# A change to a kernel

A Trainium2 kernel in raw Bass. Each change is traced through the code before it is run; then its result is given, and at the end why.

## The inputs

From the reference program:

~~~python
D_MODEL = 1024
BATCH = 1
SEQ = 256
DEPTH = 1
HEAD_DIM = 64
N_HEADS_A = 8
N_KV_A = 2
GQA_GROUP = N_HEADS_A // N_KV_A
N_HEADS_B = 8
WIDTH_A = N_HEADS_A * HEAD_DIM
WIDTH_B = N_HEADS_B * HEAD_DIM
KV_WIDTH_A = N_KV_A * HEAD_DIM
IN_WIDTH = WIDTH_A + 2 * KV_WIDTH_A + 3 * WIDTH_B
D_FF = 2816
CONV_WIDTH = 3
GRID_W = 64
ROPE_THETA = 10000.0
ROPE_AXIS_DIM = HEAD_DIM // 2
Q_BLOCK = 128
DIL_BLOCK = 64
DILATED_PATTERNS = ((128, 1), (512, 4), (2048, 16))
NORM_EPS = 1e-6
NEG_INF = -1e30
DEPTH_2 = 2
CTX_LEN = 256
ATT_HEADS = 8
ATT_HEAD_DIM = 64
ATT_QK_DIM = ATT_HEADS * 2 * ATT_HEAD_DIM
ATT_V_DIM = ATT_HEADS * 2 * ATT_HEAD_DIM
ROPE_BASE = 10000.0
ROPE_PAIRS = ATT_HEAD_DIM // 4
SSD_D_INNER = 2 * D_MODEL
SSD_HEAD_DIM = 64
SSD_HEADS = SSD_D_INNER // SSD_HEAD_DIM
SSD_GROUPS = 8
SSD_STATE = 128
SSD_CONV = 5
SSD_CHUNK = 128
SSD_CONV_DIM = SSD_D_INNER + 2 * SSD_GROUPS * SSD_STATE
D_FF_2 = 4 * D_MODEL
N_BRANCH = 2
N_MOD = 6
_drawn_inputs = setup_inputs
def setup_inputs(seed=0):
    out = dict(first_inputs(seed))
    for name, value in second_inputs(seed + 1).items():
        if name != "x":
            out[name + "_2"] = value
    return out
def setup_inputs(seed=0):
    import zlib
    import numpy as np
    out = dict(_drawn_inputs(seed))
    spreads = {}
    factors = {'conv_b': 4.52,
     'norm_mix_g_2': 4.553,
     'conv_b_2': 8.0,
     'ssd_d_2': 8.0,
     'ssd_norm_g_2': 7.683,
     'lambda_q1_2': 4.79,
     'lambda_k1_2': 8.0,
     'lambda_q2_2': 8.0,
     'lambda_k2_2': 8.0,
     'attn_subln_g_2': 8.0}
    for name, (base, spread) in spreads.items():
        noise = np.random.default_rng([zlib.crc32(name.encode()), seed]).standard_normal(out[name].shape)
        drawn = base * np.exp(spread * noise) if base else spread * noise
        out[name] = __import__('jax').numpy.asarray(drawn.astype(out[name].dtype))
    for name, factor in factors.items():
        out[name] = (out[name] * factor).astype(out[name].dtype)
    return out
~~~

## The kernel

This version passes the check below. Parts that the changes do not touch are left out, as marked.

~~~python
from contextlib import ExitStack, contextmanager
import numpy as np
import concourse.bass as bass
from concourse import mybir
F32 = mybir.dt.float32
F32R = mybir.dt.float32r
ALU = mybir.AluOpType
ACT = mybir.ActivationFunctionType
AX = mybir.AxisListType
P = 128
SEQ = 256
T = 2 * SEQ
D = 1024
KT = D // P
LT = SEQ // P
TT = T // P
HD = 64
HEADS = 8
D_FF = 2816
FFT = D_FF // P
EPS = 1e-6
LAYERS = 2
SSD_IN = 2048
GROUPS = 8
# ... lines 25 to 28 left out
HIDT = HID // P
YT = SSD_IN // P
N_MOD = 48
SLOTS = 4
SLAB = 2048
# ... lines 34 to 36 left out
    ident = (i == j).astype(np.float32)
    heads = (i // HD == j // HD).astype(np.float32)
    ones = np.ones((P, P), np.float32)
# ... lines 40 to 57 left out
    cols = [ident, heads, ones, turn(16), turn(32),
            (i > j), (i < j), (i <= j), (i >= j),
            np.cos(ang1), np.sin(ang1), np.cos(ang2), np.sin(ang2)]
# ... lines 61 to 69 left out
    def skip(self, sem, k=1):
        self.n[sem.name] = self.n.get(sem.name, 0) + k
# ... lines 72 to 76 left out
    def made(self, sem, k=1):
        self.skip(sem, k)
        return sem, k
    def need(self, sem, k=1):
        self.skip(sem, k)
        return sem, self.value(sem)
# ... lines 83 to 96 left out
def two_blocks(nc, a, const, out):
    with ExitStack() as ctx:
# ... lines 99 to 102 left out
        PS = ctx.enter_context(nc.psum_tensor("PS", [P, 8, 512], F32))
        n_const = const.shape[1]
        K = sb("constants", [P, n_const])
        AT, n_work = {}, 0
        with ExitStack() as plain:
# ... lines 108 to 112 left out
            xT = work("xT", KT, T)
            hT = work("hT", KT, T)
# ... lines 115 to 120 left out
        R = ctx.enter_context(nc.sbuf_tensor("rounded", [P, n_work], F32R))
# ... lines 122 to 129 left out
        ident, heads, ones, turn1, turn2, t_gt, t_lt, t_le, t_ge = (
# ... lines 131 to 137 left out
        rows, pieces = {}, []
# ... lines 139 to 162 left out
        V = sb("V", [P, n_rows])
# ... lines 164 to 175 left out
        mod = sb("mod", [P, N_MOD, 2])
# ... lines 177 to 180 left out
        hgate = sb("hgate", [P, KT, 2])
        eps = sb("eps", [P, 1])
        spare = sb("spare", [P, 1])
        stat = sb("stat", [P, 256])
# ... lines 185 to 198 left out
        dve_freed = sem("dve_freed")
        turned = sem("turned")
        turned_freed = sem("turned_freed")
        fence = sem("fence")
        act_step = sem("act_step")
# ... lines 204 to 209 stand in the diff
            sem, ("head_sq", "head_ms", "head_rms", "head_normed", "rot_ready", "rot_done"))
        s_ready, max_ready, p_ready, a_ready, t_ready, at_ready, o_ready, o_done = map(
            sem, ("s_ready", "max_ready", "p_ready", "a_ready", "t_ready", "at_ready", "o_ready", "o_done"))
        y_squared, y_summed, tok_rms, tok_scaled = map(sem, ("y_squared", "y_summed", "tok_rms", "tok_scaled"))
        conv_mid, taps_done, gate_act = map(sem, ("conv_mid", "taps_done", "gate_act"))
        dt_abs, dt_exp, dt_one, dt_ln, dta_ready, dec_ready, dec_exp = map(
            sem, ("dt_abs", "dt_exp", "dt_one", "dt_ln", "dta_ready", "dec_ready", "dec_exp"))
        conv_tanh, chan_ready, z_tanh = map(sem, ("conv_tanh", "chan_ready", "z_tanh"))
        dta_rounded, dta_split = map(sem, ("dta_rounded", "dta_split"))
        tok_turned, tok_ready, cb_ready, cb_masked, seg_in, seg_ready, e_ready, dtu_ready, m_ready = map(
# ... lines 220 to 225 left out
        hi_ready = sem("hi_ready")
# ... lines 227 to 230 left out
        relu_ready, squared = map(sem, ("relu_ready", "squared"))
        gated, out_ready, stored = map(sem, ("gated", "out_ready", "stored"))
# ... lines 233 to 239 left out
        def aside(buf, cols):
# ... lines 241 to 271 left out
        x_back = [view(big2, KT * T, KT, T), view(big2, KT * T, KT, SEQ)]
        y_diag = view(K, 9 * P, TT, P)
# ... lines 274 to 277 left out
        gate_at = [slabs_at("big2"), [AT["big1"] + 2 * SLAB, AT["big1"] + 3 * SLAB] + slabs_at("big2")]
        mlp_at = [slabs_at("mid_o"), slabs_at("mid_a") + [AT["mid_o"] + SLAB, AT["mid_o"]]]
        first_mlp = [[AT["big1"] + 2 * SLAB, AT["big1"] + 3 * SLAB], mlp_at[1][0:2]]
        out_sq = [view(big1, 0, KT, T), view(mid_v, SLAB, KT, SEQ)]
        h_hi, h_lo = view(R, AT["mid_o"], KT, T), view(R, AT["big2"] + KT * T, KT, T)
# ... lines 283 to 485 left out
        def _(pe):
# ... lines 487 to 528 left out
            def split_weights(hi_at, lo_at, kt, width, k, place=None):
                s, n = slab[0] % SLOTS, splits[0]
                hi_at = hi_at if place is None else [place]
# ... lines 532 to 536 left out
            def to_features(n, rhs, cols, freed, kt=KT, width=256, halves=1, loads=1, body=None,
                            rest=None, hi_at=None, lo_at=None, after=None, row_ready=None, first_at=(None, None), aside=4):
                ring_begin(freed)
                per_slab = width // P
                body = body or SLOTS * halves
                def work(j, i):
# ... lines 543 to 547 left out
                    half = j % halves
# ... lines 549 to 593 left out
            def to_tokens(n, width, n_tok, freed, parts=None, hi_at=None, after=None):
                ring_begin(freed)
                def work(j, i):
# ... lines 597 to 601 left out
                    for t in range(n_tok):
                        b = tile[0] % 4
                        ring_wait(freed)
                        for k in range(KT):
                            for n_pass, (x, w) in enumerate(passes):
                                mm = pe.matmul(PS[:, b, 0:width], x[:, k, t * P:(t + 1) * P], w[:, k, :],
# ... lines 608 to 611 left out
                        if after:
                            after(j * n_tok + t)
                bodies(n, SLOTS, work, [(tile_ready, SLOTS * n_tok), (freed, SLOTS * n_tok)]
                       + [(q, 16) for q in slot_loaded] + [(split_ready, SLOTS)] * (parts is not None))
# ... lines 616 to 624 stand in the diff
                    if k >= first and half == halves - 1:
                        for done in range(0 if k == first else k - 1, k):
                            mean_square(done, sq, cols)
                return after
            def rows(n=1):
                return lambda: pe.wait_ge(*c.need(lo_ready, n))
# ... lines 631 to 655 left out
            pe.wait_ge(*c.need(scaled, KT))
# ... lines 657 to 693 left out
            def turn_weights(u, n, src=None):
                if src is None:
                    src = amat[:, u % 2, :]
# ... lines 697 to 738 left out
            to_features(4, lambda k: mix1[:, k, :], SEQ, dve_freed, after=one_behind(hT, SEQ))
            mean_square(KT - 1, hT, SEQ)
            c.skip(scaled, KT)
            to_features(FFT, lambda k: hm_hi[1][:, k, :], SEQ, dve_freed, loads=2, body=FFT, row_ready=rows(), aside=2,
                        rest=lambda k: hm_lo[:, k, 0:SEQ], hi_at=up_at, lo_at=up_rest_at)
            splits[0] = 0
# ... lines 745 to 751 stand in the diff
                in_parts = dict(rest=lambda k: h_lo[:, k, 0:q_cols], hi_at=mix_at[l])
                hi = lambda k: h_hi[:, k, 0:q_cols]
                to_features(4, hi, q_cols, act_freed, row_ready=rows(), first_at=first_q[l], **in_parts)
                to_features(4, lambda k: h_hi[:, k, :], T, act_freed, rest=lambda k: h_lo[:, k, :], hi_at=mix_at[l])
                def rotate(n):
                    src = qT[l] if n < KT else kT
                    if n >= 4:
                        pe.wait_ge(*c.need(rot_done))
                    pe.matmul(PS[:, 4 + n % 4, 0:SEQ], turn2, src[:, n % KT, 0:SEQ], start=True, stop=True)\
                        .then_inc(*c.made(rot_ready))
                to_tokens(4, 256, TT, act_freed, parts=(h_hi, h_lo), hi_at=mix_at[l], after=rotate)
                to_features(4, hi, q_cols, act_freed, **in_parts)
# ... lines 764 to 818 left out
                to_features(4, lambda k: att_hi[l][:, k, :], q_cols, dve_freed, rest=lambda k: att_lo[l][:, k, :],
                            hi_at=mix_at[l], after=decay_sums)
# ... lines 821 to 827 left out
                def product(n, parts=range(2)):
# ... lines 829 to 837 left out
                    width = P if q < 2 else 256
# ... lines 839 to 946 left out
                def skip_gate(j, rows=range(KT)):
                    s, b = (s0 + j) % SLOTS, j % 3
                    if rows[0] == 0:
# ... lines 950 to 953 left out
                        elif freed_before[j]:
                            pe.wait_ge(*c.need(dve_freed, freed_before[j]))
# ... lines 956 to 989 left out
                def turn_scaled(f):
# ... lines 991 to 993 left out
                    for t in range(ny):
                        mm = pe.matmul(PS[:, b, t * P:(t + 1) * P], yg[:, t, f * P:(f + 1) * P], y_diag[:, t, :],
# ... lines 996 to 999 left out
                for f in range(YT):
                    turn_scaled(f)
                skip_gate(6)
                skip_gate(7)
                turn_end()
                pe.wait_ge(*c.need(act_freed, 3))
                to_features(KT, lambda k: y_hi[l][:, k, :], q_cols, dve_freed, kt=YT, width=P,
# ... lines 1007 to 1014 stand in the diff
                hid_parts = dict(rest=lambda k: hid_lo[l][:, k, :], hi_at=mlp_at[l])
                h_of, hid_of = lambda k: hm_hi[l][:, k, :], lambda k: hid_hi[l][:, k, :]
# ... lines 1017 to 1024 stand in the diff
                                after=one_behind(hT, SEQ, 2))
            mean_square(KT - 1, hT, SEQ)
            turn_begin()
            for b in range(2):
                pe.wait_ge(*c.need(scaled, 4))
                for t in range(LT):
                    turn([hT[:, 4 * b + k, t * P:(t + 1) * P] for k in range(4)])
        @block.scalar
        def _(act):
            c = Counts(act)
            tile, bank4, fences = [0], [0], [0]
            for n, p0, m, src in pieces:
                act.dma_start(vstage[p0:p0 + m, n, :], src).then_inc(vec_loaded, 16)
            for name in ("qa_norm_g", "qb_norm_g", "ka_norm_g", "kb_norm_g"):
                r = rows[name]
# ... lines 1040 to 1045 left out
                act.wait_ge(fence, 4 * fences[0])
            def norm(cols):
                for k in range(KT):
                    act.activation(hT[:, k, 0:cols], xT[:, k, 0:cols], ACT.Square).then_inc(*c.made(squares))
# ... lines 1050 to 1057 stand in the diff
                    act.activation(spare[:, 0:1], eps[:, 0:1], ACT.Sqrt)
                act.activation(sq[:, k, 0:cols], xT[:, k, 0:cols], ACT.Square).then_inc(*c.made(squares))
            def round_first(slabs, n, at):
                act.wait_ge(*slab_loaded[slabs[n]])
                act.activation(view(R, at[n], SLAB), ring[:, slabs[n] % SLOTS, :], ACT.Copy).then_inc(*c.made(round_ready))
            def unload(dst, cols, func=ACT.Copy, scale=1.0):
# ... lines 1064 to 1066 left out
                act.activation(dst, PS[:, b:b + 1, 0:cols], func, scale=scale).then_inc(*c.made(act_freed))
            def unloads(n, dst, cols, func=ACT.Copy, scale=1.0):
# ... lines 1069 to 1084 left out
            def turned_to(dst, n, gain=None, freed=turned_freed):
# ... lines 1086 to 1090 left out
                else:
                    act.activation(dst, PS[:, b, 0:n], ACT.Copy, scale=gain).then_inc(*c.made(freed))
# ... lines 1093 to 1102 left out
            for e, name in enumerate(("c_2", "c_ctx_2")):
                act.activation(craw[:, :, e], V[:, rows[name]:rows[name] + KT], ACT.Copy).then_inc(*c.made(act_step))
            act.wait_ge(*c.sofar(act_step))
            act.activation(ctan[:, :, :], craw[:, :, :], ACT.Tanh, scale=0.5).then_inc(*c.made(cond_tanh))
# ... lines 1107 to 1115 left out
            def head_roots(n):
                act.wait_ge(*c.need(head_ms))
                act.activation(sq1[:, 2 * n:2 * n + 2, :], PS[:, 4 + n % 4, :].rearrange("p (a b) -> p a b", a=2), ACT.Sqrt,
                               scale=1.0 / HD, bias=eps[:, 0:1]).then_inc(*c.made(head_rms))
# ... lines 1120 to 1134 left out
            def exp1(u):
# ... lines 1136 to 1138 left out
                for e in range(2):
                    src = PS[:, 2 * (u % 2) + e, 0:SEQ] if UNITS1[u][0] == "A" else atmp[:, u % 2, e * SEQ:(e + 1) * SEQ]
                    ins = act.activation(prob[:, u % 2, e * SEQ:(e + 1) * SEQ], src, ACT.Exp,
                                         bias=stat[:, 2 * u + e:2 * u + e + 1], accum_out=stat[:, 64 + 2 * u + e:65 + 2 * u + e])
# ... lines 1143 to 1158 left out
            for t in range(LT):
                for e in range(2):
                    act.activation(junk[:, 0:512], o1[:, t, e * 512:(e + 1) * 512], ACT.Square,
                                   accum_out=stat[:, 128 + 2 * t + e:129 + 2 * t + e]).then_inc(*c.made(act_step))
# ... lines 1163 to 1176 left out
            for k in range(KT):
                act.wait_ge(*c.need(scaled))
                act.activation(hm_hi[1][:, k, :], PS[:, 5 + k % 3, 0:SEQ], ACT.Copy).then_inc(*c.made(hi_ready))
# ... lines 1180 to 1182 left out
            def taps(j):
                for e in range(2):
                    b = (tile0 + 2 * j + e) % 4
                    act.wait_ge(*c.need(tile_ready))
                    act.activation(cv1[:, j % 2, e, :], PS[:, b, 0:SEQ], ACT.Identity, scale=col("conv_w", 44 + 22 * e + j),
                                   bias=col("conv_b", 22 * e + j)).then_inc(*c.made(conv_mid))
# ... lines 1189 to 1202 left out
            for l in range(LAYERS):
                halves = 2 if l == 0 else 1
                q_cols = halves * SEQ
# ... lines 1206 to 1209 left out
                if l == 0:
                    square_of_tile(6, hT, T)
                    round_first(slabs, 0, first_q[l])
                    square_of_tile(7, hT, T)
                    root(T)
                    round_first(slabs, 1, first_q[l])
                else:
                    for k in range(KT):
                        if k >= KT - 2:
                            round_first(slabs, k - KT + 2, first_q[l])
                        square_of_tile(k, hT, T)
                    root(T)
                    round_slab(slabs, 2, mix_at[l])
# ... lines 1223 to 1234 stand in the diff
                if l == 0:
                    unloads(KT, lambda j: qT[l][:, bass.ds(j, 1), :], T, scale=HD ** -0.5)
                    unloads(KT, lambda j: kT[:, bass.ds(j, 1), :], T)
                    with c.loop(4, [(tile_ready, 4), (act_freed, 4)]) as i:
                        for t in range(TT):
                            unload(v2[:, t:t + 1, bass.ds(i * 256, 256)], 256)
                    unloads(KT, lambda j: merged[l][:, bass.ds(j, 1), :], T, ACT.Tanh, 0.5)
                else:
                    for j in range(KT):
                        unload(qT[l][:, j:j + 1, :], SEQ, scale=HD ** -0.5)
# ... lines 1245 to 1257 left out
                act.dma_start(aside(x_aside, q_cols), xT[:, :, 0:q_cols]).then_inc(*c.made(put_aside, 16))
                units = units2(l)
                def exp2(u):
# ... lines 1261 to 1265 left out
                    for e in range(2):
                        act.activation(prob[:, u % 2, e * T:e * T + nk], PS[:, 2 * (u % 2) + e, 0:nk], ACT.Exp,
                                       bias=stat[:, 2 * u + e:2 * u + e + 1],
                                       accum_out=stat[:, 64 + 2 * u + e:65 + 2 * u + e]).then_inc(*c.made(p_ready))
                def sum_squares(u):
                    h, t = units[u]
                    act.wait_ge(*c.need(o_done))
                    act.wait_ge(*c.sofar(act_step))
                    act.activation(rms[:, 0:P], o2[:, t, h * P:(h + 1) * P], ACT.Square,
                                   accum_out=stat[:, 192 + t * HEADS + h:193 + t * HEADS + h]).then_inc(*c.made(act_step))
# ... lines 1276 to 1286 left out
                act.activation(stat[:, 224:224 + ny * HEADS], stat[:, 192:192 + ny * HEADS], ACT.Sqrt, scale=1.0 / P,
                               bias=eps[:, 0:1]).then_inc(*c.made(tok_rms))
# ... lines 1289 to 1336 left out
                def middle(g, p, j):
# ... lines 1338 to 1340 left out
                    act.activation(chans[l][p][:, j, 0:cols], PS[:, j % 3, 0:cols], ACT.Identity, scale=V[:, bass.ds(g * st + (cw + 64 + off), 1)],
                                   bias=V[:, bass.ds(g * st + (cb + off), 1)]).then_inc(*c.made(conv_mid))
# ... lines 1343 to 1349 left out
                def gate_of_z(p, b):
                    act.wait_ge(*c.need(tile_ready))
                    act.activation(sz[p][:, 2 * b:2 * b + 2, :], PS[:, (4 + b) % 3, :].rearrange("p (t n) -> p t n", t=2), ACT.Tanh,
                                   scale=0.5).then_inc(*c.made(z_tanh))
# ... lines 1354 to 1492 left out
                act.dma_start(x_back[l], aside(x_aside, q_cols)).then_inc(*c.made(taken_back, 16))
# ... lines 1494 to 1497 left out
                act.dma_start(back[l], aside(merged_aside, q_cols)).then_inc(*c.made(taken_back, 16))
                passed(KT)
                for k in range(KT):
# ... lines 1501 to 1503 left out
                    act.activation(merged_hi[l][:, k, :], back[l][:, k, :], ACT.Copy).then_inc(*c.made(hi_ready))
                passed(KT)
                c.skip(dve_freed, KT)
                s0 = first_slab["mlp", l]
                slabs = range(s0, s0 + HIDT)
                for k in range(KT):
                    square_of_tile(k, out_sq[l], q_cols)
                    if k in (3, 5):
                        round_first(slabs, k // 2 - 1, first_mlp[l])
                root(q_cols)
# ... lines 1514 to 1522 stand in the diff
                        round_first(slabs, 3, [None, None, *mlp_at[l]])
                c.skip(lo_ready, 3 * KT + halves * KT)
                def square(n):
# ... lines 1526 to 1528 left out
                    act.activation(PS[:, b, 0:q_cols], PS[:, b, 0:q_cols], ACT.Square).then_inc(*c.made(squared))
                    act.wait_ge(*c.sofar(squared))
                    act.activation(hid_hi[l][:, n:n + 1, :], PS[:, b:b + 1, 0:q_cols], ACT.Copy).then_inc(*c.made(hi_ready))
                if l == 0:
                    for half in range(2):
# ... lines 1534 to 1540 left out
                else:
# ... lines 1542 to 1550 left out
                    for n in range(3 + HIDT // 2, HIDT):
                        round_slab(slabs, n, mlp_at[l])
                        k, half = divmod(n - HIDT // 2 - 5, 2)
# ... lines 1554 to 1569 left out
        def _(dve):
# ... lines 1571 to 1576 left out
            def settle(sem=None):
                dve.wait_ge(*c.sofar(sem or dve_step))
            def step(ins):
                return ins.then_inc(*c.made(dve_step))
            def bc(ap, n, axis=2):
                return ap.unsqueeze(2).broadcast_to([P, ap.shape[1], n])
            def bc_mid(ap, n):
                return ap.unsqueeze(1).broadcast_to([P, n, ap.shape[1]])
# ... lines 1585 to 1592 stand in the diff
                        dve.wait_ge(*taken[k - 3])
                    for e in range(-(-cols // SEQ)):
                        r = slice(e * SEQ, (e + 1) * SEQ)
# ... lines 1596 to 1603 stand in the diff
            def passed(n):
                c.skip(tile_ready, n)
                tile[0] += n
            def next_tile():
                b = tile[0] % 4
# ... lines 1609 to 1614 stand in the diff
                bank4[0] += 1
                dve.wait_ge(*c.need(hi_ready))
                dve.scalar_tensor_tensor(out=lo, in0=PS[:, b, 0:n], scalar=gain, in1=hi, op0=ALU.mult, op1=ALU.subtract)\
                    .then_inc(*c.made(turned_freed))
            def rest_of(lo, x, hi):
                dve.wait_ge(*c.need(hi_ready))
# ... lines 1621 to 1639 left out
            dve.memset(eps[:, :], EPS).then_inc(*c.made(vec_ready))
            dve.wait_ge(small_loaded, 16 * 9 * LAYERS)
            for l in range(LAYERS):
                for n in range(2):
# ... lines 1644 to 1646 left out
                    ins = dve.reduce_sum(lam_s[:, 2 * l + n:2 * l + n + 1], pr, AX.X)
                    if l == LAYERS - 1 and n == 1:
                        ins.then_inc(*c.made(lam_sum))
# ... lines 1650 to 1686 left out
            for n in range(3):
                dve.wait_ge(*c.need(rot_ready))
                t2 = rot1[:, n, :].rearrange("p (a b) -> p a b", a=2)
                src = raw1[:, 2 * n:2 * n + 2, :]
# ... lines 1691 to 1697 left out
            def max1(u):
                kind, hp, q = UNITS1[u]
                dve.wait_ge(*c.need(s_ready))
                if kind == "A":
                    src = PS[:, 2 * (u % 2):2 * (u % 2) + 2, 0:SEQ]
                else:
# ... lines 1704 to 1710 left out
                    src = atmp[:, u % 2, :].rearrange("p (a b) -> p a b", a=2)
                dve.tensor_reduce(stat[:, 2 * u:2 * u + 2], src, AX.X, ALU.max, negate=True).then_inc(*c.made(max_ready))
            def weights1(u):
# ... lines 1714 to 1717 left out
                src = prob[:, u % 2, 0:T]
# ... lines 1719 to 1722 left out
                else:
                    for e in range(2):
                        r = slice(e * SEQ, (e + 1) * SEQ)
                        ins = dve.scalar_tensor_tensor(out=dst[:, r], in0=src[:, r], scalar=1.0, in1=times_seen[q],
                                                       op0=ALU.mult, op1=ALU.mult, accum_out=rs[:, e:e + 1])
                        if e:
                            ins.then_inc(*c.made(a_ready))
                    settle(a_ready)
                    step(dve.reciprocal(stat[:, 160 + 2 * u:162 + 2 * u], rs))
            def out1(u):
# ... lines 1733 to 1735 left out
                dve.tensor_tensor(o1[:, q, c0:c0 + 2 * HD].rearrange("p (a b) -> p a b", a=2),
                                  PS[:, 7, 0:2 * HD].rearrange("p (a b) -> p a b", a=2),
                                  bc(stat[:, 160 + 2 * u:162 + 2 * u], HD), ALU.mult).then_inc(*c.made(o_done))
# ... lines 1739 to 1755 left out
            for t in range(LT):
                for e in range(2):
                    h = o1[:, t, e * 512:(e + 1) * 512]
                    dve.tensor_scalar(h, h, stat[:, 144 + 2 * t + e:145 + 2 * t + e], None, ALU.mult).then_inc(*c.made(tok_scaled))
            for k in range(KT):
                b = next_tile()
                dve.tensor_tensor(xT[:, k, 0:SEQ], xT[:, k, 0:SEQ], PS[:, b, 0:SEQ], ALU.add).then_inc(*c.made(dve_freed))
# ... lines 1763 to 1765 left out
            for j in range(FFT):
                for e in range(2):
# ... lines 1768 to 1774 left out
                    dve.scalar_tensor_tensor(out=cv[:, 0:SEQ - 1], in0=PS[:, b, 1:SEQ], scalar=col("conv_w", 88 + 22 * e + j),
                                             in1=cv[:, 0:SEQ - 1], op0=ALU.mult, op1=ALU.add).then_inc(*c.made(taps_done))
# ... lines 1777 to 1781 left out
                dve.tensor_tensor(PS[:, bv, 0:SEQ], PS[:, bg, 0:SEQ], cv1[:, j % 2, 1, :], ALU.mult).then_inc(*c.made(dve_freed))
                settle()
                settle(dve_freed)
                dve.tensor_tensor(ffn_lo[:, n, :], PS[:, bv:bv + 1, 0:SEQ], ffn_hi[:, n, :], ALU.subtract)\
                    .then_inc(*c.made(dve_freed))
            tile[0] += 2 * FFT
            def mods_of_mix(l):
                part_of_mods(l, 0, 2 * EARLY)
                gain_of_norm(l, amix, 8, "norm_mix_g_2")
                dve.tensor_scalar(hgate[:, :, :], mod[:, 16:24, :], 0.5, None, ALU.mult).then_inc(*c.made(mods_ready))
                settle(mods_ready)
            mods_of_mix(0)
            for k in range(KT):
                b = next_tile()
                dve.tensor_tensor(xT[:, k, 0:SEQ], xT[:, k, 0:SEQ], PS[:, b, 0:SEQ], ALU.add).then_inc(*c.made(dve_freed))
            for l in range(LAYERS):
                halves = 2 if l == 0 else 1
# ... lines 1799 to 1807 stand in the diff
                norm(lambda k, e: amix[:, k, e:e + 1], T, rest_of_mix)
                passed(8 + 8)
                for n in range(2 * KT):
                    h = (qT[l] if n < KT else kT)[:, n % KT, 0:SEQ]
# ... lines 1812 to 1817 left out
                    dve.tensor_tensor(h, h, rot2[:, n % 2, :], ALU.add).then_inc(*c.made(rot_done))
# ... lines 1819 to 1827 left out
                def weights2(u):
# ... lines 1829 to 1838 left out
                    dve.scalar_tensor_tensor(out=amat[:, u % 2, 0:nk], in0=prob[:, u % 2, T:T + nk], scalar=r1,
                                             in1=prob[:, u % 2, 0:nk], op0=ALU.mult, op1=ALU.add).then_inc(*c.made(a_ready))
# ... lines 1841 to 1869 left out
                for t in range(TT):
                    b = next_tile()
                    dve.tensor_tensor(dtx[0][:, t, :], PS[:, b, 0:64], head_in[:, l, 0:64], ALU.add).then_inc(*c.made(dve_freed))
# ... lines 1873 to 1877 left out
                dve.tensor_scalar(dtx[3][:, :, :], dtx[2][:, :, :], 1.0, None, ALU.add).then_inc(*c.made(dt_one))
# ... lines 1879 to 1915 left out
                def taps(g, p, j):
# ... lines 1917 to 1922 left out
                    for n, d in enumerate((-2, -1, 1, 2)):
                        to, fr = slice(max(0, -d), SEQ - max(0, d)), slice(max(0, d), SEQ - max(0, -d))
                        ins = dve.scalar_tensor_tensor(out=cv[:, :, to], in0=u[:, :, fr],
# ... lines 1926 to 1959 left out
                def starts(g):
# ... lines 1961 to 1964 left out
                    for n in range(1, 3):
                        settle()
                        for d, order in enumerate((F_STATES, B_STATES)):
                            for r in range(GH):
                                e, m = 128 + 32 * d + g * GH + r, slice(r * HD, (r + 1) * HD)
                                ins = dve.scalar_tensor_tensor(out=hin[:, 3 * d + n, m], in0=hin[:, 3 * d + n - 1, m],
# ... lines 1971 to 2048 left out
                for t in range(ny):
                    dve.tensor_scalar(y_diag[:, t, :], ident, stat[:, 192 + t:193 + t], None, ALU.mult).then_inc(*c.made(tok_scaled))
# ... lines 2051 to 2055 left out
                settle(dve_freed)
                for k in range(KT):
                    b = next_tile()
                    g = gs[:, k, 0:q_cols]
                    m = back[l][:, k, :]
                    dve.scalar_tensor_tensor(out=g, in0=g, scalar=1.0, in1=PS[:, b, 0:q_cols], op0=ALU.add, op1=ALU.mult)\
                        .then_inc(*c.made(dve_freed))
                    settle(dve_freed)
                    dve.tensor_tensor(m, m, g, ALU.add).then_inc(*c.made(gated))
# ... lines 2065 to 2071 stand in the diff
                            r = slice(e * SEQ, (e + 1) * SEQ)
                            ins = dve.scalar_tensor_tensor(out=xT[:, k, r], in0=PS[:, b, r], scalar=gate_of(k, e), in1=src[:, k, r],
# ... lines 2074 to 2084 stand in the diff
                norm(lambda k, e: amlp[:, k, e:e + 1], q_cols, rest_of_mlp)
                def relu_of():
                    b = next_tile()
                    h = PS[:, b, 0:q_cols]
                    dve.tensor_scalar(h, h, 0.0, None, ALU.max).then_inc(*c.made(relu_ready))
                    return b
                def rest_of_hidden(n, b):
                    dve.wait_ge(*c.need(hi_ready))
                    dve.tensor_tensor(hid_lo[l][:, n, :], PS[:, b, 0:q_cols], hid_hi[l][:, n, :], ALU.subtract)\
# ... lines 2094 to 2100 left out
                        b0 = b1
                    rest_of_hidden(n_tiles - 1, b0)
                if l == 0:
                    for half in range(2):
# ... lines 2105 to 2111 stand in the diff
                    add_gated(lambda k, e: mod[:, 40 + k, e:e + 1])
            norm(lambda k, e: col("final_norm_g_2", k), SEQ)
        @block.gpsimd
        def _(pool):
# ... lines 2116 to 2136 left out
            def rest_in_place(s, hi_at, lo_at, size):
                raw, hi, lo = ring[:, s, :], view(R, hi_at, size), view(R, lo_at, size)
                for r in in_pieces(size):
                    ins = pool.tensor_tensor(lo[:, r], raw[:, r], hi[:, r], ALU.subtract)
                ins.then_inc(*c.made(split_ready))
# ... lines 2142 to 2148 left out
            def split(slabs, hi_at):
                def one(q, i, slope, free_slope):
# ... lines 2151 to 2157 left out
                    for r in in_pieces(SLAB):
                        ins = pool.tensor_tensor(hi[:, r], raw[:, r], ones[:, 0:1].broadcast_to([P, 512]), ALU.mult)
                    ins.then_inc(*c.made(pool_step))
# ... lines 2161 to 2163 left out
                body, turns = min(4, len(slabs)), len(slabs) // 4
# ... lines 2165 to 2181 left out
            for l in range(LAYERS):
# ... lines 2183 to 2214 left out
                def group(g, first=False):
                    nxt, after = g + 1 < GROUPS, g + 2 < GROUPS
# ... lines 2217 to 2310 left out
~~~

## The check

Each version is built for the chip and then run in the instruction-level simulator with its race detector on. The run must end, and the outputs must be finite and agree with the reference within bounds. A version can fail by a data race, a semaphore race, a deadlock, NaN or inf, wrong values, a read of memory that it has not written, or a refusal by the build. The simulator fills memory that was never written with NaN and refuses most reads of bytes that still belong to an earlier tile.

## Change 1, to the kernel above

~~~diff
--- before.py
+++ after.py
@@ -204,6 +204,7 @@
         dve_step = sem("dve_step")
         pool_step = sem("pool_step")
         squares, mean_sq, rms_ready, scaled = map(sem, ("squares", "mean_sq", "rms_ready", "scaled"))
+        sq_summed, rms_diag, rms_spread = map(sem, ("sq_summed", "rms_diag", "rms_spread"))
         vec_ready, lam_sum, lam_exp, cond_tanh, cond_ready, mods_ready = map(
             sem, ("vec_ready", "lam_sum", "lam_exp", "cond_tanh", "cond_ready", "mods_ready"))
         head_sq, head_ms, head_rms, head_normed, rot_ready, rot_done = map(
@@ -616,9 +617,33 @@
                 ring_end(freed)
             def mean_square(k, sq, cols):
                 pe.wait_ge(*c.need(squares))
-                mm = pe.matmul(PS[:, 4, 0:cols], ones, sq[:, k, 0:cols], start=(k == 0), stop=(k == KT - 1))
+                if cols == T:
+                    mm = sums_by_token(k, sq, k == 0)
+                else:
+                    mm = pe.matmul(PS[:, 4, 0:cols], ones, sq[:, k, 0:cols], start=(k == 0), stop=(k == KT - 1))
                 if k == KT - 1:
                     mm.then_inc(*c.made(mean_sq))
+                    if cols == T:
+                        spread_rms()
+            def sums_by_token(k, sq, first):
+                for t in range(TT):
+                    mm = pe.matmul(PS[:, 4, t:t + 1], sq[:, k, t * P:(t + 1) * P], ones[:, 0:1], start=first and t == 0,
+                                   stop=(k == KT - 1 and t == TT - 1))
+                return mm
+            def spread_rms():
+                for t in range(TT):
+                    pe.wait_ge(*c.need(rms_diag))
+                    mm = pe.matmul(PS[:, 4, t * P:(t + 1) * P], ones, y_diag[:, t, :], start=True, stop=True)
+                mm.then_inc(*c.made(rms_spread))
+            def mean_of_sums(sq):
+                pe.wait_ge(*c.need(sq_summed))
+                sums_by_token(0, sq, True)
+                c.skip(squares, KT - 2)
+                for k in (KT - 2, KT - 1):
+                    pe.wait_ge(*c.need(squares))
+                    mm = sums_by_token(k, sq, False)
+                mm.then_inc(*c.made(mean_sq))
+                spread_rms()
             def one_behind(sq, cols, halves=1, first=1):
                 def after(n):
                     k, half = divmod(n, halves)
@@ -745,7 +770,10 @@
             to_features(2 * KT, lambda k: ffn_hi[:, k, :], SEQ, dve_freed, kt=FFT // 2, width=P, halves=2, body=2 * KT,
                         rest=lambda k: ffn_lo[:, k, :], hi_at=down_at, after=one_behind(hT, T, 2))
             for l in range(LAYERS):
-                mean_square(KT - 1, hT, T)
+                if l == 0:
+                    mean_square(KT - 1, hT, T)
+                else:
+                    mean_of_sums(hT)
                 c.skip(scaled, 2 * KT)
                 n_half = 2 if l == 0 else 1
                 q_cols = n_half * SEQ
@@ -1007,8 +1035,11 @@
                             rest=lambda k: y_lo(l, k), hi_at=gate_at[l])
                 c.skip(gated, KT)
                 to_features(4, lambda k: merged_hi[l][:, k, :], q_cols, dve_freed, rest=lambda k: merged_lo[l][:, k, :],
-                            hi_at=gate_at[l], row_ready=rows(), aside=2, after=one_behind(out_sq[l], q_cols, first=2))
-                mean_square(KT - 1, out_sq[l], q_cols)
+                            hi_at=gate_at[l], row_ready=rows(), aside=2, after=one_behind(out_sq[l], q_cols, first=2) if l else None)
+                if l == 0:
+                    mean_of_sums(out_sq[l])
+                else:
+                    mean_square(KT - 1, out_sq[l], q_cols)
                 c.skip(scaled, n_half * KT)
                 first_row = dict(row_ready=rows(n_half), first_at=first_mlp[l], aside=4 if l == 0 else 2)
                 h_parts = dict(rest=lambda k: hm_lo[:, k, 0:q_cols], hi_at=mlp_at[l])
@@ -1017,8 +1048,7 @@
                 if l == 0:
                     for half in range(2):
                         to_features(HIDT // 4, h_of, T, lo_ready, **h_parts, **(first_row if half == 0 else {}))
-                        to_features(KT, hid_of, T, dve_freed, kt=YT, width=P, body=KT, **hid_parts,
-                                    after=one_behind(hT, T) if half else None)
+                        to_features(KT, hid_of, T, dve_freed, kt=YT, width=P, body=KT, **hid_parts)
                 else:
                     to_features(HIDT // 2, h_of, SEQ, lo_ready, **h_parts, **first_row)
                     to_features(2 * KT, hid_of, SEQ, dve_freed, kt=YT, width=P, halves=2, body=2 * KT, **hid_parts,
@@ -1050,8 +1080,8 @@
                 root(cols)
             def root(cols):
                 act.wait_ge(*c.need(mean_sq))
-                act.activation(PS[:, 4, 0:cols], PS[:, 4, 0:cols], ACT.Sqrt, scale=1.0 / D, bias=eps[:, 0:1])\
-                    .then_inc(*c.made(rms_ready))
+                ms, to = (PS[:, 4, 0:TT], stat[:, 204:204 + TT]) if cols == T else (PS[:, 4, 0:cols], PS[:, 4, 0:cols])
+                act.activation(to, ms, ACT.Sqrt, scale=1.0 / D, bias=eps[:, 0:1]).then_inc(*c.made(rms_ready))
             def square_of_tile(k, sq, cols):
                 act.wait_ge(*c.need(dve_freed))
                 if k == KT - 2:
@@ -1223,12 +1253,19 @@
                 act.wait_ge(*c.need(mods_ready))
                 for k in range(KT):
                     halves_of = [slice(e * SEQ, (e + 1) * SEQ) for e in range(2)]
-                    act.wait_ge(*c.need(scaled, 2))
+                    def normed():
+                        for e, r in enumerate(halves_of):
+                            act.activation(hT[:, k, r], PS[:, 5 + k % 3, r], ACT.Identity, bias=mod[:, k, e:e + 1])
+                    if k:
+                        act.wait_ge(*c.need(scaled, 2))
+                        normed()
                     for e, r in enumerate(halves_of):
-                        act.activation(hT[:, k, r], PS[:, 5 + k % 3, r], ACT.Identity, bias=mod[:, k, e:e + 1])
-                    for e, r in enumerate(halves_of):
-                        ins = act.activation(h_hi[:, k, r], PS[:, 5 + k % 3, r], ACT.Identity, bias=mod[:, k, e:e + 1])
-                    ins.then_inc(*c.made(hi_ready))
+                        if k == 0:
+                            act.wait_ge(*c.need(scaled))
+                        act.activation(h_hi[:, k, r], PS[:, 5 + k % 3, r], ACT.Identity, bias=mod[:, k, e:e + 1])\
+                            .then_inc(*c.made(hi_ready))
+                    if k == 0:
+                        normed()
                     if l == 0 and k == 3:
                         round_first(slabs, 2, [None, None, *mix_at[l]])
                 round_first(slabs, 3, [None, None, *mix_at[l]] if l == 0 else mix_at[l])
@@ -1514,9 +1551,9 @@
                 if l == 0:
                     round_first(slabs, 2, [None, None, *mlp_at[l]])
                 for k in range(KT):
-                    act.wait_ge(*c.need(scaled, halves))
                     for e in range(halves):
                         r = slice(e * SEQ, (e + 1) * SEQ)
+                        act.wait_ge(*c.need(scaled))
                         act.activation(hm_hi[l][:, k, r], PS[:, 5 + k % 3, r], ACT.Identity, bias=mod[:, 24 + k, e:e + 1])\
                             .then_inc(*c.made(hi_ready))
                     if l == 0 and k == 3:
@@ -1585,8 +1622,16 @@
             def norm(gain, cols, rest=None):
                 dve.wait_ge(*c.need(rms_ready))
                 rstd = PS[:, 4, :]
-                step(dve.reciprocal(rstd[:, 0:cols], rstd[:, 0:cols]))
-                settle()
+                if cols == T:
+                    step(dve.reciprocal(stat[:, 208:208 + TT], stat[:, 204:204 + TT]))
+                    settle()
+                    for t in range(TT):
+                        dve.tensor_scalar(y_diag[:, t, :], ident, stat[:, 208 + t:209 + t], None, ALU.mult)\
+                            .then_inc(*c.made(rms_diag))
+                    dve.wait_ge(*c.need(rms_spread))
+                else:
+                    step(dve.reciprocal(rstd[:, 0:cols], rstd[:, 0:cols]))
+                    settle()
                 taken = []
                 for k in range(KT):
                     if rest and k >= 3:
@@ -1596,8 +1641,8 @@
                         dst = PS[:, 5 + k % 3, r] if rest else hT[:, k, r]
                         dve.scalar_tensor_tensor(out=dst, in0=xT[:, k, r], scalar=gain(k, e), in1=rstd[:, r],
                                                  op0=ALU.mult, op1=ALU.mult).then_inc(*c.made(scaled))
-                    if rest and k:
-                        rest(k - 1)
+                    if rest and k != 1:
+                        rest(k and k - 1)
                         taken.append(c.sofar(lo_ready))
                 if rest:
                     rest(KT - 1)
@@ -1609,6 +1654,18 @@
                 tile[0] += 1
                 dve.wait_ge(*c.need(tile_ready))
                 return b
+            def sum_squares(k, sq):
+                if k < 3:
+                    return
+                dve.wait_ge(*c.need(squares, 2 if k == 3 else 1))
+                settle()
+                ins = dve.tensor_tensor(sq[:, 0, :], sq[:, 0, :], sq[:, k - 2, :], ALU.add)
+                if k < KT - 1:
+                    step(ins)
+                else:
+                    ins.then_inc(*c.made(sq_summed))
+                    c.skip(squares, 2)
+            c.skip(squares, 3 * KT)
             bank4 = [KT + -(-n_stage // 4) + KT]
             def rest_of_turned(lo, hi, gain, n):
                 b = 4 + bank4[0] % 4
@@ -1799,9 +1856,9 @@
                 q_cols = halves * SEQ
                 ny = len(y_chunks(l))
                 def rest_of_mix(k):
-                    dve.wait_ge(*c.need(hi_ready))
                     for e in range(2):
                         r = slice(e * SEQ, (e + 1) * SEQ)
+                        dve.wait_ge(*c.need(hi_ready))
                         ins = dve.scalar_tensor_tensor(out=h_lo[:, k, r], in0=PS[:, 5 + k % 3, r], scalar=mod[:, k, e:e + 1],
                                                        in1=h_hi[:, k, r], op0=ALU.add, op1=ALU.subtract)
                     ins.then_inc(*c.made(lo_ready))
@@ -2065,7 +2122,7 @@
                     for done in range(k - 1, k if k < KT - 1 else KT):
                         if done >= 0:
                             rest_of(merged_lo[l][:, done, :], back[l][:, done, :], merged_hi[l][:, done, :])
-                def add_gated(gate_of, src=xT):
+                def add_gated(gate_of, src=xT, sq=None):
                     for k in range(KT):
                         b = next_tile()
                         for e in range(halves):
@@ -2074,11 +2131,13 @@
                                                            op0=ALU.mult, op1=ALU.add)
                             if e == halves - 1:
                                 ins.then_inc(*c.made(dve_freed))
-                add_gated(lambda k, e: hgate[:, k, e:e + 1], x_back[l])
+                        if sq:
+                            sum_squares(k, sq)
+                add_gated(lambda k, e: hgate[:, k, e:e + 1], x_back[l], None if l else out_sq[l])
                 def rest_of_mlp(k):
-                    dve.wait_ge(*c.need(hi_ready, halves))
                     for e in range(halves):
                         r = slice(e * SEQ, (e + 1) * SEQ)
+                        dve.wait_ge(*c.need(hi_ready))
                         dve.scalar_tensor_tensor(out=hm_lo[:, k, r], in0=PS[:, 5 + k % 3, r], scalar=mod[:, 24 + k, e:e + 1],
                                                  in1=hm_hi[l][:, k, r], op0=ALU.add, op1=ALU.subtract)\
                             .then_inc(*c.made(lo_ready))
@@ -2105,7 +2164,7 @@
                         hidden(YT)
                         if half:
                             mods_of_mix(1)
-                        add_gated(lambda k, e: mod[:, 40 + k, e:e + 1])
+                        add_gated(lambda k, e: mod[:, 40 + k, e:e + 1], xT, hT if half else None)
                         settle(dve_freed)
                 else:
                     hidden(HIDT)
~~~

### Trace

1. The diff, hunk by hunk.
 - New semaphores `sq_summed`, `rms_diag`, `rms_spread`.
 - PE `mean_square`: for `cols == T`, per-token sums go into `PS[:, 4, 0:4]`. `spread_rms` then broadcasts through `y_diag` into bank 4. `mean_of_sums` serves sums made by DVE.
 - PE layer top: layer 1 uses `mean_of_sums(hT)`. PE gate row: layer 0 uses `mean_of_sums(out_sq[0])`. The MLP-down row loses its `after`.
 - ACT `root`: for T it writes `stat[:, 204:208]`.
 - ACT mix loop: at k = 0, waits on `scaled` are per half, `hi_ready` is per half, and `normed()` comes last. For every k there are two `hi_ready` increments.
 - ACT MLP loop: one `scaled` wait per half.
 - DVE `norm`: T uses `stat[:, 208:212]`, `y_diag`, `rms_diag`, `rms_spread`. The `rest` schedule becomes `k != 1`.
 - DVE `sum_squares`, `c.skip(squares, 3 * KT)`, per-half `hi_ready` waits in `rest_of_mix` and `rest_of_mlp`, and `add_gated(..., sq)`.

2. Token sums. `sq[:, k, t*P:(t+1)*P]` is the stationary operand and `ones[:, 0:1]` the moving one, so column t receives the sums of tokens t*128 to t*128+127, one per partition. At k = 0, t = 0, `start` clears the bits of bank 4. Columns 1 to 3 then find clear bits and overwrite; for k ≥ 1 all four accumulate. The Trainium skill's PSUM page allows one clearing matmul followed by groups on disjoint columns. The scale `1.0 / D` is unchanged. The sums are right.

3. Spread. out[m, n] = sum over p of `ones`[p, m] * `y_diag`[p, t, n] = rstd of token t*128+n on every partition. Each `start=True` clears bits only, so columns already written keep their data. PE overwrites the mean columns after `rms_diag`, which follows `rms_ready` from ACT, so the Sqrt has read them. DVE reads bank 4 after `rms_spread`, which rides on the last of the four matmuls. This closes on `dve.wait_ge(*c.need(rms_spread))`.

4. Does `y_diag` still hold something live? It starts at column 9 * 128 of `K`, behind the nine matrices, over 512 columns. That is where `np.cos(ang1), np.sin(ang1)` begin. Their widths are in left-out lines, but `y_diag` is already written in layer 0 before layer 1 rotates, so only first-block tables can lie there safely. The first T norm comes after the first block's rotation. PE reads from an earlier use end before the tiles that DVE waits for in `add_gated`. No fault shows.

5. `stat` columns 204 to 211 lie inside 192 to 223, which `sum_squares(u)` on ACT fills during attention. The mix norm is finished before attention. The layer 0 MLP norm comes after the `tok_rms` Sqrt has read 192 to 223. The other printed SSD use writes 192 to 195 only. There is no overlap in time in the printed lines.

6. `squares` counts on DVE. Three rows of eight precede layer 0's gate row: first-block mix, first-block MLP, layer 0 mix. The skip gives 24. At k = 3 the wait is 26 (tiles 0, 1) and `sq[1]` is added to `sq[0]`; k = 4 waits 27 and adds `sq[2]`; k = 7 waits 30 and adds `sq[5]`, raises `sq_summed`, then skips two to 32. `settle()` orders each add after the previous `step`. PE skips 6 and waits for 31 and 32, adding tiles 6 and 7. Layer 1 runs from 32 to 40 likewise. The counts agree.

7. Could DVE's new waits block? At tile k it needs the square of tile k-2, which needs `dve_freed` for k-2, already given. Before the change PE, after tile k, waited for the square of k-1, which is stricter. ACT's `round_first` sits after squares 3 and 5 in the gate row, or before 6 and 7 in the layer 1 loop, and DVE never needs 6 or 7. No cycle is visible.

8. `rest` schedule: k = 0 calls `rest(0)`, k = 1 none, k = 2 `rest(1)`, k = 3 `rest(2)`, k = 7 `rest(6)`, then `rest(7)`. `taken[0]` belongs to `rest(0)`, so k = 3 waiting on `taken[0]` matches the reuse of bank 5, and k = 4 on `taken[1]` that of bank 6.

9. At k = 0 `normed()` reads bank 5 after both `hi_ready` increments. Can DVE's k = 3 write overtake it? `rest(1)`, at trip 2, waits for k = 1's increments, carried by ACT instructions queued behind `normed()` of k = 0. The PSUM page gives ScalarE a strict FIFO queue, and k = 3 is issued after that wait. That WAR closes on `rest(1)`'s `hi_ready` wait. Counts match: two made and two needed per k.

10. Half-by-half waits inside one bank. In `norm`, DVE for k = 0 writes `PS[:, 5, 0:256]`, increments `scaled`, then writes `PS[:, 5, 256:512]` and increments again, with no wait between. ACT formerly waited for both: `act.wait_ge(*c.need(scaled, 2))` or `halves`. Now in the mix loop `if k == 0: act.wait_ge(*c.need(scaled))` passes after the first half. ACT reads `PS[:, 5, 0:256]` while DVE writes `PS[:, 5, 256:512]`. One fp32 bank is 512 columns, so both lie in bank 5, on all 128 partitions.

11. Does anything order that pair? DVE's second half waits on nothing of ACT's, and ACT's first read waits only for the first half. The bytes are disjoint, but the PSUM page says two engines on one bank and quadrant at once raise a collision, with disjoint columns measured too, and tells the author to guard by bank and quadrant.

12. The second side: `rest_of_mix(0)` now waits for one `hi_ready`, then DVE reads `PS[:, 5, 0:256]` while ACT reads `PS[:, 5, 256:512]` for its second `h_hi`. After that, ACT's `normed()` reads bank 5 while DVE is still in `rest(0)`. Before, the single increment on the last ACT read held DVE off the bank.

13. The MLP of layer 0 repeats it on every k, with halves = 2: ACT's first read can meet DVE's second write, and ACT's second read meets DVE's first `rest_of_mlp` read. For k = 0 both engines go straight on. In layer 1, halves = 1, so only the mix norm's k = 0 is affected there.

14. Remaining operands: DVE's `scalar_tensor_tensor` keeps one PSUM tensor input; `tensor_scalar` takes a [P, 1] pointer scalar from SBUF; `root` reads PSUM and writes SBUF on ACT; PE reads SBUF only. All are legal.

15. Weighing. Sums, counts, ring waits and reuse of `y_diag` and `stat` close; the riskiest of these, `normed()` after `hi_ready`, closes on `rest(1)`. What remains is ACT and DVE in the same PSUM bank and quadrants with nothing ordering them, met first in layer 0's mix norm at k = 0. Values in the simulator would stay right because the columns are disjoint, so a failure would be reported as a bank conflict; if only byte overlap is tested, the version passes. The forecast is a PSUM bank conflict.

Verdict before the run: it fails with a data race (chance of passing: 45 in 100).

### Result

The version failed with a data race.

~~~text
PsumBankConflict: PSUM bank conflict (core 0): Activation READ(PS) and the earlier DVE WRITE(PS) both use PSUM bank 5, partitions 0-31, and nothing orders them: the earlier instruction is DVE instruction #345 and engine Activation is only synchronized with DVE instructions through #344.
Prior Instruction I-18875 : DVE TensorScalarPtr out=[dt.float32@PS_set+2816:[[4096, 128], [1, 256]]] in=[dt.float32@xT_set+256:[[4096, 128], [1, 256]], dt.float32@amix_set+1:[[16, 128], [1, 1]], dt.float32@PS_set+2304:[[4096, 128], [1, 256]]] op0=AluOpType.mult reverse0=False op1=AluOpType.mult reverse1=False apply_transpose=False is_tensor_scalar_addr=False is_scalar_tensor_tensor=True is_tensor_tensor_scan=False negate_second_output=False  update:S[scaled]++1
Current Instruction I-14767 : ACT Activation wait:S[scaled]>=17 out=[dt.float32r@rounded_set+36864:[[45056, 128], [1, 256]]] in=[dt.float32@PS_set+2560:[[4096, 128], [1, 256]], dt.float32@mod_set:[[96, 128], [1, 1]], 1, 0] func=ActivationFunctionType.Identity  update:S[hi_ready]++1
~~~

## Trying a fix

Steps 10 to 13 found this. PS_set+2560 and PS_set+2816 are the two halves of bank 5 at k = 0; `scaled`>=17 (16 from the two earlier norms, plus one) orders only DVE's first half, through #344, not #345. ACT must wait for both halves and DVE for ACT's last read.

~~~diff
--- before.py
+++ after.py
@@ -1254,17 +1254,10 @@
                 for k in range(KT):
                     halves_of = [slice(e * SEQ, (e + 1) * SEQ) for e in range(2)]
-                    def normed():
-                        for e, r in enumerate(halves_of):
-                            act.activation(hT[:, k, r], PS[:, 5 + k % 3, r], ACT.Identity, bias=mod[:, k, e:e + 1])
-                    if k:
-                        act.wait_ge(*c.need(scaled, 2))
-                        normed()
+                    act.wait_ge(*c.need(scaled, 2))
                     for e, r in enumerate(halves_of):
-                        if k == 0:
-                            act.wait_ge(*c.need(scaled))
-                        act.activation(h_hi[:, k, r], PS[:, 5 + k % 3, r], ACT.Identity, bias=mod[:, k, e:e + 1])\
-                            .then_inc(*c.made(hi_ready))
-                    if k == 0:
-                        normed()
+                        act.activation(hT[:, k, r], PS[:, 5 + k % 3, r], ACT.Identity, bias=mod[:, k, e:e + 1])
+                    for e, r in enumerate(halves_of):
+                        ins = act.activation(h_hi[:, k, r], PS[:, 5 + k % 3, r], ACT.Identity, bias=mod[:, k, e:e + 1])
+                    ins.then_inc(*c.made(hi_ready))
                     if l == 0 and k == 3:
                         round_first(slabs, 2, [None, None, *mix_at[l]])
@@ -1552,7 +1545,7 @@
                     round_first(slabs, 2, [None, None, *mlp_at[l]])
                 for k in range(KT):
+                    act.wait_ge(*c.need(scaled, halves))
                     for e in range(halves):
                         r = slice(e * SEQ, (e + 1) * SEQ)
-                        act.wait_ge(*c.need(scaled))
                         act.activation(hm_hi[l][:, k, r], PS[:, 5 + k % 3, r], ACT.Identity, bias=mod[:, 24 + k, e:e + 1])\
                             .then_inc(*c.made(hi_ready))
@@ -1857,7 +1850,7 @@
                 ny = len(y_chunks(l))
                 def rest_of_mix(k):
+                    dve.wait_ge(*c.need(hi_ready))
                     for e in range(2):
                         r = slice(e * SEQ, (e + 1) * SEQ)
-                        dve.wait_ge(*c.need(hi_ready))
                         ins = dve.scalar_tensor_tensor(out=h_lo[:, k, r], in0=PS[:, 5 + k % 3, r], scalar=mod[:, k, e:e + 1],
                                                        in1=h_hi[:, k, r], op0=ALU.add, op1=ALU.subtract)
@@ -2136,7 +2129,7 @@
                 add_gated(lambda k, e: hgate[:, k, e:e + 1], x_back[l], None if l else out_sq[l])
                 def rest_of_mlp(k):
+                    dve.wait_ge(*c.need(hi_ready, halves))
                     for e in range(halves):
                         r = slice(e * SEQ, (e + 1) * SEQ)
-                        dve.wait_ge(*c.need(hi_ready))
                         dve.scalar_tensor_tensor(out=hm_lo[:, k, r], in0=PS[:, 5 + k % 3, r], scalar=mod[:, 24 + k, e:e + 1],
                                                  in1=hm_hi[l][:, k, r], op0=ALU.add, op1=ALU.subtract)\
~~~

ACT reads a bank only after DVE's last write to it, and DVE reads it back only after ACT's last read, in both norms. Counts close: one `hi_ready` per k in the mix, `halves` in the MLP. The early `rest(0)` and the token sums stay. The remaining risk is a later fault in the reuse of `y_diag` or `stat`, or in the new `squares` counts, which the first conflict hid. It is judged the smaller one. Chance of passing: 77 in 100.

The patched version passed the check.

The run confirms that whole-bank waits in both norms clear the conflict and that no later fault shows in `y_diag`, `stat` or the `squares` counts; the patched version was not run on a chip. The patch cures the fault. It gives up the half-by-half overlap in both norms, while the early `rest(0)` and the token sums stay. Its four hunks ran together, so none is proven alone.

## Why change 1 failed

The rule comes from the Trainium skill's PSUM page: two engines must be kept apart by bank and quadrant, not by address. Before the change, ACT's wait for both halves and DVE's wait for ACT's last `h_hi` or `hm_hi` read kept these lines apart in both directions.

A chip is exposed too wherever the two accesses overlap in time: the page measured such collisions between ScalarE and VectorE, on disjoint columns as well, with error 1004 and mostly wrong data for the reader.

The trace in hindsight. Steps 10 and 11 decided it.

Step 13 is false in "only the mix norm's k = 0 is affected there": `rest_of_mix` waits for one `hi_ready` per half at every k, so DVE's first read can meet ACT's second `h_hi` read for all eight k (no run tested this pair).

Step 5 is false in "The other printed SSD use writes 192 to 195 only": the printed line reads `stat[:, 192 + t:193 + t]` as a scalar.

Step 4 rested on left-out table widths, and step 5 on left-out `stat` uses; the patched version passed with both reuses in place. The message settles that disjoint columns of one bank are reported. The later pairs of steps 12 and 13 were never reported by themselves, and the patched version orders them as well.

To carry over. When a wait on a PSUM producer is split into halves to start a reader earlier, check whether both halves lie in one bank and quadrant; if so, any two of TensorE, ScalarE and VectorE need a wait that covers every access of the other to that bank and quadrant, in both directions.
